# A change to a kernel

A Trainium2 kernel in Tile. Each change is traced through the code before it is run; then its result is given, and at the end why.

## The inputs

From the reference program:

~~~python
D_MODEL = 2048
BATCH = 1
SEQ = 256
DEPTH = 2
CHUNK = 64
Q_BLOCK = 128
CONV_DIM = D_MODEL
CONV_WIDTH = 31
N_HEADS = 16
QK_NOPE = 128
QK_ROPE = 64
QK_HEAD = QK_NOPE + QK_ROPE
V_HEAD = 128
MLA_DIM = N_HEADS * V_HEAD
Q_LORA = 512
KV_LORA = 512
ROPE_THETA = 10000.0
EPS = 1e-6
IN_SIZES = (CONV_DIM, CONV_DIM, CONV_DIM, Q_LORA, KV_LORA, QK_ROPE, MLA_DIM, D_MODEL, D_MODEL)
IN_DIM = 3 * CONV_DIM + Q_LORA + KV_LORA + QK_ROPE + MLA_DIM + 2 * D_MODEL
kernel_name = "hybrid_conformer_mla_gated_merge"
_drawn_inputs = setup_inputs
def setup_inputs(seed: int = 0) -> dict:
    key = jax.random.key(seed)
    ks = jax.random.split(key, 24)
    f32 = jnp.float32
    def nrm(k, shape, scale):
        return jax.random.normal(k, shape, f32) * scale
    def gain(k, shape):
        return 1.0 + 0.02 * jax.random.normal(k, shape, f32)
    x = jax.random.normal(ks[0], (BATCH, SEQ, D_MODEL), f32)
    offsets = jax.random.randint(ks[1], (BATCH, 1), 0, 1024, dtype=jnp.int32)
    positions = offsets + jnp.arange(SEQ, dtype=jnp.int32)[None, :]
    return {
        "x": x,
        "positions": positions,
        "norm_g": gain(ks[2], (DEPTH, D_MODEL)),
        "w_in": nrm(ks[3], (DEPTH, D_MODEL, IN_DIM), D_MODEL ** -0.5),
        "conv_w": nrm(ks[4], (DEPTH, CONV_WIDTH, CONV_DIM), CONV_WIDTH ** -0.5),
        "conv_b": nrm(ks[5], (DEPTH, CONV_DIM), 0.02),
        "conv_ln_g": gain(ks[6], (DEPTH, CONV_DIM)),
        "conv_ln_b": nrm(ks[7], (DEPTH, CONV_DIM), 0.02),
        "q_a_g": gain(ks[8], (DEPTH, Q_LORA)),
        "w_uq": nrm(ks[9], (DEPTH, Q_LORA, N_HEADS * QK_HEAD), Q_LORA ** -0.5),
        "kv_a_g": gain(ks[10], (DEPTH, KV_LORA)),
        "w_ukv": nrm(ks[11], (DEPTH, KV_LORA, N_HEADS * (QK_NOPE + V_HEAD)), KV_LORA ** -0.5),
        "q_norm_g": gain(ks[12], (DEPTH, QK_HEAD)),
        "k_norm_g": gain(ks[13], (DEPTH, QK_HEAD)),
        "w_proj_conv": nrm(ks[14], (DEPTH, CONV_DIM, D_MODEL), CONV_DIM ** -0.5),
        "w_proj_mla": nrm(ks[15], (DEPTH, MLA_DIM, D_MODEL), MLA_DIM ** -0.5),
        "w_out": nrm(ks[16], (DEPTH, D_MODEL, D_MODEL), D_MODEL ** -0.5),
    }
def setup_inputs(seed=0):
    import zlib
    import numpy as np
    out = dict(_drawn_inputs(seed))
    spreads = {}
    factors = {'norm_g': 6.338,
     'conv_b': 4.653,
     'conv_ln_g': 8.0,
     'conv_ln_b': 8.0,
     'q_a_g': 8.0,
     'kv_a_g': 8.0,
     'q_norm_g': 8.0,
     'k_norm_g': 8.0}
    for name, (base, spread) in spreads.items():
        noise = np.random.default_rng([zlib.crc32(name.encode()), seed]).standard_normal(out[name].shape)
        drawn = base * np.exp(spread * noise) if base else spread * noise
        out[name] = __import__('jax').numpy.asarray(drawn.astype(out[name].dtype))
    for name, factor in factors.items():
        out[name] = (out[name] * factor).astype(out[name].dtype)
    return out
~~~

## The kernel

This version passes the check below.

~~~python
from collections import deque
from contextlib import ExitStack
import numpy as np
import concourse.bass as bass
import concourse.tile as tile
from concourse import mybir
from concourse._compat import with_exitstack
from concourse.masks import make_identity
F32 = mybir.dt.float32
F32R = mybir.dt.float32r
I32 = mybir.dt.int32
AF = mybir.ActivationFunctionType
ALU = mybir.AluOpType
AX = mybir.AxisListType
PSUM = bass.MemoryType.PSUM
P = 128
T = 2
SEQ = 256
D = 2048
NCT = D // P
DEPTH = 2
CONV_W = 31
PAD = CONV_W - 1
N_HEADS = 16
NOPE = 128
ROPE = 64
HALF = ROPE // 2
QK = NOPE + ROPE
VH = 128
LORA = 512
DOWN = 2 * LORA + ROPE
NPAIR = N_HEADS // 2
CHUNK = 64
EPS = 1e-6
MASKED = -3.0e38
RSQRT_SEED = float(0x5F3759DF)
O_A, O_GLU, O_CGATE = 0, D, 2 * D
O_DOWN = 3 * D
O_MGATE = O_DOWN + DOWN
O_GCONV = O_MGATE + D
O_GMLA = O_GCONV + D
DOWN_BLOCKS = ((0, 384), (384, 384), (768, 320))
C_CB, C_LG, C_LB, C_QG, C_KG, C_CW = 0, 16, 32, 48, 49, 50
C_N = C_CW + NCT * CONV_W
R_QA, R_KVA, R_QR, R_KR, R_N = 0, LORA, 2 * LORA, 2 * LORA + ROPE, 2 * LORA + 2 * ROPE
KG = 4
KS = 2
N_WARM = 9
SUMS_AFTER = 2
REVOLUTION_PIECES = 6
def revolution_pieces():
    from fractions import Fraction
    pi = Fraction(
        "3.14159265358979323846264338327950288419716939937510582097494459230781640628620899"
    )
    rest, out = 1 / (2 * pi), []
    for i in range(REVOLUTION_PIECES):
        unit = Fraction(1, 1 << (12 * (i + 1)))
        n = int(rest / unit)
        out.append(float(n * unit))
        rest -= n * unit
    return out
def blocks_of_layer():
    s = {"win": [], "wuq": [], "wukv": [], "wpc": [], "wpm": [], "wo": []}
    for _, n in DOWN_BLOCKS:
        s["win"].append(n)
    s["win"] += [512] * 24
    s["wuq"] = [2 * QK] * NPAIR
    s["wukv"] = [2 * (NOPE + VH)] * NPAIR
    for w in ("wpc", "wpm", "wo"):
        s[w] = [512] * 4
    return s
@with_exitstack
def trunk(ctx: ExitStack, tc: tile.TileContext, xT, x, g_in, pos, win, wuq, wukv, wpc, wpm, wo, cst, rows, invf, out):
    nc = tc.nc
    pool = lambda name, bufs, **kw: ctx.enter_context(tc.tile_pool(name=name, bufs=bufs, **kw))
    const = pool("const", 1)
    layer_c = pool("layer_c", 1)
    raw_p = pool("raw", 3)
    split_p = pool("split", 3)
    big = pool("big", 6)
    uv_p = pool("uv", 9)
    work = pool("work", 1)
    work2 = pool("work2", 2)
    wide_p = pool("wide", 4)
    small = pool("small", 2)
    dram = pool("dram", 1, space=bass.MemoryType.DRAM)
    acc_p = pool("acc", 4, space=PSUM)
    tp_p = pool("tp", 2, space=PSUM)
    s_p = pool("s", 1, space=PSUM)
    x1_dram = dram.tile([T, P, D], F32, name="x1_dram")
    streams = {"win": (win, 16), "wuq": (wuq, 4), "wukv": (wukv, 4), "wpc": (wpc, 16), "wpm": (wpm, 16), "wo": (wo, 16)}
    taken = {}
    pieces, splits = [], []
    def plan(layer, stream):
        ap, nk = streams[stream]
        i, at = taken.get((layer, stream), (0, 0))
        n = blocks_of_layer()[stream][i]
        mine = []
        for g in range(nk // KG):
            size = P * KG * n
            pieces.append((ap[layer, at : at + size].rearrange("(p k c) -> p k c", p=P, k=KG), n))
            at += size
            for h in range(KG // KS):
                splits.append((len(pieces) - 1, h, n))
                mine.append(len(splits) - 1)
        taken[layer, stream] = (i + 1, at)
        return nk, n, mine
    plans = []
    for l in range(DEPTH):
        order = [("down", i, "win") for i in range(len(DOWN_BLOCKS))] + [("glu", 0, "win")]
        for b in range(NPAIR):
            order += [("uq", b, "wuq"), ("ukv", b, "wukv")]
            if b + 1 < 8:
                order.append(("glu", b + 1, "win"))
        for kind, s in (("mgate", "win"), ("gmla", "win"), ("pmla", "wpm"), ("gconv", "win"), ("cgate", "win"), ("pconv", "wpc"), ("wout", "wo")):
            order += [(kind, i, s) for i in range(4)]
        plans.append([(k, i, plan(l, s)) for k, i, s in order])
    loaded, done = {}, {}
    LOAD_AHEAD, SPLIT_AHEAD = 2, 2
    SPLIT_SOONER = 100
    def load(i):
        if i >= len(pieces) or i in loaded:
            return
        ap, n = pieces[i]
        t = raw_p.tile([P, KG, n], F32, tag="raw", name=f"raw{i}")
        step = KS if i == 0 else KG
        for k in range(0, KG, step):
            if i == 0:
                load_x(k // step)
            nc.sync.dma_start(t[:, k : k + step, :], ap[:, k : k + step, :])
        loaded[i] = t
    def split(i):
        if i >= len(splits) or i in done:
            return
        piece, h, n = splits[i]
        load(piece)
        r = loaded[piece][:, h * KS : (h + 1) * KS, :]
        hi = split_p.tile([P, KS, n], F32R, tag="hi", name=f"hi{i}")
        lo = split_p.tile([P, KS, n], F32R, tag="lo", name=f"lo{i}")
        with tc.high_priority(offset=SPLIT_SOONER):
            nc.scalar.copy(hi, r)
            nc.vector.tensor_sub(lo, r, hi.bitcast(F32))
        done[i] = hi, lo
        for a in range(1, LOAD_AHEAD + 1):
            load(piece + a)
    attn, fill = deque(), deque()
    budget = {"fill": 0.0, "rate": 0.0}
    def background():
        if attn:
            attn.popleft()()
        budget["fill"] = min(budget["fill"] + budget["rate"], 4.0)
        while fill and budget["fill"] > 0:
            cost, f = fill.popleft()
            budget["fill"] -= cost
            f()
    def drain(q):
        while q:
            f = q.popleft()
            (f[1] if isinstance(f, tuple) else f)()
    def product(planned, stat, evacuate):
        nk, n, mine = planned
        pts = [acc_p.tile([P, 512], F32, tag="acc", name=f"acc{mine[0]}_{t}") for t in range(T)]
        for j, i in enumerate(mine):
            for a in range(SPLIT_AHEAD + 1):
                split(i + a)
            hi, lo = done[i]
            for t in range(T):
                for kk in range(KS):
                    k = j * KS + kk
                    sh, sl = stat(k, t)
                    first, last = k == 0, k == nk - 1
                    nc.tensor.matmul(pts[t][:, :n], sh, hi[:, kk, :], start=first, stop=False)
                    nc.tensor.matmul(pts[t][:, :n], sh, lo[:, kk, :], start=False, stop=False)
                    nc.tensor.matmul(pts[t][:, :n], sl, hi[:, kk, :], start=False, stop=last)
            if j < len(mine) - 1:
                background()
        for t in range(T):
            evacuate(t, pts[t][:, :n])
        background()
    def stat_of(hi, lo):
        return lambda k, t: (hi[:, k, t * P : (t + 1) * P], lo[:, k, t * P : (t + 1) * P])
    def rsqrt(y, ms):
        shape = list(ms.shape)
        t = (wide_p if shape[-1] > 8 else work).tile(shape, F32, tag="w" if shape[-1] > 8 else f"rsq{shape[-1]}", name="rsq_t")
        yi, ti = y.bitcast(I32), t.bitcast(I32)
        nc.vector.tensor_scalar(ti, ms.bitcast(I32), 1, None, op0=ALU.logical_shift_right)
        nc.vector.tensor_scalar(yi, ti, -1.0, RSQRT_SEED, op0=ALU.mult, op1=ALU.add)
        for _ in range(3):
            nc.vector.tensor_mul(t, y, y)
            nc.vector.scalar_tensor_tensor(t, t, -0.5, ms, op0=ALU.mult, op1=ALU.mult)
            nc.vector.scalar_tensor_tensor(y, t, 1.5, y, op0=ALU.add, op1=ALU.mult)
    def rms_factor(out_ap, sums, n):
        ms = small.tile(list(sums.shape), F32, tag=f"ms{sums.shape[-1]}", name="ms")
        nc.vector.tensor_scalar(ms, sums, 1.0 / n, EPS, op0=ALU.mult, op1=ALU.add)
        rsqrt(out_ap, ms)
    ident = const.tile([P, P], F32, name="ident")
    make_identity(nc, ident)
    ones = const.tile([P, P], F32, name="ones")
    nc.vector.memset(ones, 1.0 / D)
    cos2 = const.tile([P, T, 2, HALF], F32, name="cos2")
    sin2 = const.tile([P, T, 2, HALF], F32, name="sin2")
    zeros = work.tile([P, 512], F32R, tag="junk", name="zeros")
    nc.vector.memset(zeros.bitcast(F32), 0.0)
    nc.scalar.copy(sin2[:, 0, 0, :], ones[:, :HALF])
    warm = tp_p.tile([P, 512], F32, tag="tp", name="warm")
    for i in range(N_WARM):
        nc.tensor.matmul(warm, zeros[:, :P], zeros, start=i == 0, stop=i == N_WARM - 1)
    gains = const.tile([P, DEPTH, NCT], F32, name="gains")
    nc.sync.dma_start(gains, g_in)
    x_in = big.tile([P, NCT, SEQ], F32, tag="big", name="x_in")
    x_chunks = [(0, 2), (2, 4), (4, 8), (8, 12), (12, 16)]
    def load_x(i):
        a, b = x_chunks[i]
        nc.sync.dma_start(x_in[:, a:b, :], xT[:, a:b, :])
    def rope_tables():
        n = T * HALF
        invf_t = const.tile([P, HALF], F32, name="invf_t")
        nc.gpsimd.dma_start(invf_t, invf.partition_broadcast(P))
        pos_t = const.tile([P, T], I32, name="pos_t")
        nc.gpsimd.dma_start(pos_t, pos)
        posf = const.tile([P, T], F32, name="posf")
        nc.vector.tensor_copy(posf, pos_t)
        ang = const.tile([P, T, HALF], F32, name="ang")
        for t in range(T):
            nc.vector.tensor_scalar(ang[:, t, :], invf_t, posf[:, t : t + 1], None, op0=ALU.mult)
        ah = const.tile([P, T, HALF], F32R, name="ang_hi")
        nc.vector.tensor_copy(ah, ang)
        al = const.tile([P, T, HALF], F32, name="ang_lo")
        nc.vector.tensor_sub(al, ang, ah.bitcast(F32))
        turn = const.tile([P, T, HALF], F32, name="turn")
        whole = const.tile([P, T, HALF], F32, name="whole")
        frac = const.tile([P, T, HALF], F32, name="frac")
        big_half = 1.5 * 2.0**23
        def reduce_to(dst, src, scale):
            nc.vector.tensor_scalar(whole, src, scale, big_half, op0=ALU.mult, op1=ALU.add)
            nc.vector.tensor_scalar(whole, whole, -big_half, None, op0=ALU.add)
            nc.vector.scalar_tensor_tensor(dst, src, scale, whole, op0=ALU.mult, op1=ALU.subtract)
        first = True
        for piece in revolution_pieces():
            for a in (ah.bitcast(F32), al):
                reduce_to(turn if first else frac, a, piece)
                if not first:
                    nc.vector.tensor_add(turn, turn, frac)
                first = False
        for dst, shift in ((sin2, 0.0), (cos2, 0.25)):
            nc.vector.tensor_scalar(frac, turn, shift, None, op0=ALU.add)
            reduce_to(ang, frac, 1.0)
            for h in range(2):
                nc.scalar.activation(dst[:, :, h, :], ang, AF.Sin, scale=2.0 * np.pi)
    rinv_x = const.tile([P, T], F32, name="rinv_x")
    ss_x = const.tile([P, T, 4], F32, name="ss_x")
    def sum_x():
        tot = small.tile([P, T], F32, tag="totx", name="totx")
        nc.vector.reduce_sum(tot, ss_x, axis=AX.X)
        rms_factor(rinv_x, tot, D)
    h_hi = big.tile([P, NCT, SEQ], F32R, tag="big", name="h_hi")
    h_lo = big.tile([P, NCT, SEQ], F32R, tag="big", name="h_lo")
    load(0)
    for i in range(2, len(x_chunks)):
        load_x(i)
        if i < len(x_chunks) - 1:
            load(i - 1)
    consts = []
    for l in range(DEPTH):
        c = const.tile([P, C_N], F32, name=f"cst{l}")
        consts.append(c)
    for c in range(NCT):
        g = gains[:, 0, c : c + 1]
        nc.scalar.activation(h_hi[:, c, :], x_in[:, c, :], AF.Copy, scale=g)
        nc.vector.scalar_tensor_tensor(
            h_lo[:, c, :], x_in[:, c, :], g, h_hi[:, c, :].bitcast(F32), op0=ALU.mult, op1=ALU.subtract
        )
    def first_sums(t, c):
        xt = wide_p.tile([P, 512], F32, tag="w", name="xres")
        nc.sync.dma_start(xt, x[t, :, c * 512 : (c + 1) * 512])
        junk = work.tile([P, 512], F32, tag="junk", name="junk")
        nc.scalar.activation(junk, xt, AF.Square, accum_out=ss_x[:, t, c : c + 1])
    for l in range(DEPTH):
        last_layer = l == DEPTH - 1
        C = consts[l]
        col = lambda base, i=0, C=C: C[:, base + i : base + i + 1]
        planned = plans[l]
        down_row = big.tile([P, T * DOWN + R_N], F32, tag="big", name=f"down{l}")
        down = down_row[:, : T * DOWN].rearrange("p (t n) -> p t n", t=T)
        row = down_row[:, T * DOWN :]
        nc.sync.dma_start(row, rows[l].partition_broadcast(P))
        nc.sync.dma_start(C, cst[l])
        qkc = big.tile([P, 2, 8, SEQ], F32R, tag="big", name=f"qkc{l}")
        ss_d = small.tile([P, 3, T], F32, tag="ss_d", name="ss_d")
        r_d = small.tile([P, 2, T], F32, tag="r_d", name="r_d")
        kpe = layer_c.tile([P, T, ROPE], F32, tag="kpe", name="kpe")
        ccq = layer_c.tile([P, T, ROPE], F32, tag="ccq", name="ccq")
        ssq_t = layer_c.tile([P, T, ROPE], F32, tag="ssq_t", name="ssq_t")
        gqk = layer_c.tile([P, 1], F32, tag="gqk", name="gqk")
        def down_evac(i, t, ps, down=down):
            at, n = DOWN_BLOCKS[i]
            nc.scalar.activation(down[:, t, at : at + n], ps, AF.Copy, scale=rinv_x[:, t : t + 1])
        def down_after(down=down, qkc=qkc, ss_d=ss_d, r_d=r_d, kpe=kpe, ccq=ccq, ssq_t=ssq_t, gqk=gqk, row=row, C=C):
            for t in range(T):
                for i, (a, n) in enumerate(((0, LORA), (LORA, LORA), (2 * LORA, ROPE))):
                    junk = work.tile([P, 512], F32, tag="junk", name="junk")
                    nc.scalar.activation(junk[:, :n], down[:, t, a : a + n], AF.Square, accum_out=ss_d[:, i, t : t + 1])
            rms_factor(r_d.rearrange("p a t -> p (a t)"), ss_d[:, 0:2, :].rearrange("p a t -> p (a t)"), LORA)
            for i in range(2):
                for t in range(T):
                    d = down[:, t, i * LORA : (i + 1) * LORA]
                    nc.vector.scalar_tensor_tensor(
                        d, d, r_d[:, i, t : t + 1], row[:, i * LORA : (i + 1) * LORA], op0=ALU.mult, op1=ALU.mult
                    )
            for c in range(0, 8, 2):
                tp = tp_p.tile([P, 2, SEQ], F32, tag="tp", name="tp_d")
                for j in range(2):
                    for t in range(T):
                        nc.tensor.transpose(
                            tp[:, j, t * P : (t + 1) * P], down[:, t, (c + j) * P : (c + j + 1) * P], ident
                        )
                nc.scalar.copy(qkc[:, 0, c : c + 2, :], tp)
                nc.vector.tensor_sub(qkc[:, 1, c : c + 2, :], tp, qkc[:, 0, c : c + 2, :].bitcast(F32))
            def gained(dst, table, base):
                g = row[:, base : base + ROPE].unsqueeze(1).broadcast_to([P, T, ROPE])
                nc.vector.tensor_mul(dst, table.rearrange("p t h d -> p t (h d)"), g)
            gained(ccq, cos2, R_KR)
            gained(ssq_t, sin2, R_KR)
            ka = work.tile([P, T, ROPE], F32, tag="qa", name="ka")
            kb = work.tile([P, T, ROPE], F32, tag="qb", name="kb")
            kp = down[:, :, 2 * LORA :]
            nc.vector.tensor_mul(ka, kp, ccq)
            nc.vector.tensor_mul(kb, kp, ssq_t)
            nc.vector.tensor_sub(kpe[:, :, :HALF], ka[:, :, :HALF], kb[:, :, HALF:])
            nc.vector.tensor_add(kpe[:, :, HALF:], kb[:, :, :HALF], ka[:, :, HALF:])
            gained(ccq, cos2, R_QR)
            gained(ssq_t, sin2, R_QR)
            nc.vector.tensor_mul(gqk, C[:, C_QG : C_QG + 1], C[:, C_KG : C_KG + 1])
        qk_t = big.tile([P, 14 * SEQ], F32R, tag="big", name=f"qk_t{l}")
        nope_t = qk_t[:, : 8 * SEQ].rearrange("p (i h s) -> p i h s", i=4, h=2)
        rope_t = qk_t[:, 8 * SEQ : 12 * SEQ].rearrange("p (i h s) -> p i h s", i=2, h=2)
        rope_l = qk_t[:, 12 * SEQ :].rearrange("p (h s) -> p h s", h=2)
        nc.gpsimd.memset(rope_l.bitcast(F32), 0.0)
        pv = big.tile([P, 3584], F32R, tag="big", name=f"pv{l}")
        pt_h, pt_l = (pv[:, i * 768 : (i + 1) * 768].rearrange("p (h q) -> p h q", h=2) for i in range(2))
        v_split = [
            [pv[:, 1536 + i * 512 : 2048 + i * 512].rearrange("p (t h d) -> p t h d", t=T, h=2) for i in (2 * j, 2 * j + 1)]
            for j in range(2)
        ]
        o_sb = big.tile([P, N_HEADS, SEQ], F32, tag="big", name=f"o_sb{l}")
        rinv = layer_c.tile([P, T, N_HEADS], F32, tag="rinv", name="rinv")
        pairs = {}
        def pair_of(b, pairs=pairs, v_split=v_split):
            if b not in pairs:
                pairs[b] = dict(
                    q=work2.tile([P, T, 2, QK], F32, tag="q", name="q"),
                    k=work2.tile([P, T, 2, NOPE], F32, tag="k", name="k"),
                    r=work2.tile([P, 2, T, 2, ROPE], F32, tag="r", name="r"),
                    vh=v_split[b % 2][0],
                    vl=v_split[b % 2][1],
                    ss=small.tile([P, 2, T, 2], F32, tag="ss_p", name="ss_p"),
                )
            return pairs[b]
        def uq_evac(b, t, ps, pair_of=pair_of):
            p = pair_of(b)
            nc.scalar.copy(p["q"][:, t].rearrange("p h d -> p (h d)"), ps)
            for h in range(2):
                junk = work.tile([P, 512], F32, tag="junk", name="junk")
                nc.scalar.activation(
                    junk[:, :QK], ps[:, h * QK : (h + 1) * QK], AF.Square, accum_out=p["ss"][:, 0, t, h : h + 1]
                )
        def ukv_evac(b, t, ps, pair_of=pair_of):
            p = pair_of(b)
            v = ps.rearrange("p (h a d) -> p h a d", h=2, a=2)
            nc.scalar.copy(p["vh"][:, t], v[:, :, 1, :])
            nc.vector.tensor_sub(p["vl"][:, t], v[:, :, 1, :], p["vh"][:, t].bitcast(F32))
            nc.scalar.copy(p["k"][:, t], v[:, :, 0, :])
            for h in range(2):
                junk = work.tile([P, 512], F32, tag="junk", name="junk")
                nc.scalar.activation(junk[:, :NOPE], v[:, h, 0, :], AF.Square, accum_out=p["ss"][:, 1, t, h : h + 1])
        def attention(b, pair_of=pair_of, ss_d=ss_d, kpe=kpe, ccq=ccq, ssq_t=ssq_t, gqk=gqk, nope_t=nope_t, rope_t=rope_t, rope_l=rope_l, o_sb=o_sb, pt_h=pt_h, pt_l=pt_l, rinv=rinv):
            p = pair_of(b)
            st = {}
            def stats():
                ss, q, k = p["ss"], p["q"], p["k"]
                nc.vector.tensor_add(ss[:, 1], ss[:, 1], ss_d[:, 2, :].unsqueeze(2).broadcast_to([P, T, 2]))
                r = small.tile([P, 2, T, 2], F32, tag="r_p", name="r_p")
                flat = lambda a: a.rearrange("p a t h -> p (a t h)")
                rms_factor(flat(r), flat(ss), QK)
                rs = small.tile([P, T, 2], F32, tag="rs_p", name="rs_p")
                nc.vector.tensor_scalar(rs, r[:, 0], float(QK**-0.5), None, op0=ALU.mult)
                st["rs"] = rs
                rk = r[:, 1].unsqueeze(3)
                nc.vector.tensor_mul(k, k, rk.broadcast_to([P, T, 2, NOPE]))
                nc.vector.tensor_mul(
                    p["r"][:, 1], kpe.unsqueeze(2).broadcast_to([P, T, 2, ROPE]), rk.broadcast_to([P, T, 2, ROPE])
                )
                qr = q[:, :, :, NOPE:]
                qa = work.tile([P, T, 2, ROPE], F32, tag="qa", name="qa")
                qb = work.tile([P, T, 2, ROPE], F32, tag="qb", name="qb")
                nc.vector.tensor_mul(qa, qr, ccq.unsqueeze(2).broadcast_to([P, T, 2, ROPE]))
                nc.vector.tensor_mul(qb, qr, ssq_t.unsqueeze(2).broadcast_to([P, T, 2, ROPE]))
                qr = p["r"][:, 0]
                nc.vector.tensor_sub(qr[:, :, :, :HALF], qa[:, :, :, :HALF], qb[:, :, :, HALF:])
                nc.vector.tensor_add(qr[:, :, :, HALF:], qb[:, :, :, :HALF], qa[:, :, :, HALF:])
            halves = (slice(0, ROPE), slice(ROPE, 2 * ROPE))
            def turn_nope(which):
                src = p["qk"[which]]
                tp = tp_p.tile([P, 2, SEQ], F32, tag="tp", name="tp_qk")
                for h in range(2):
                    for t in range(T):
                        nc.tensor.transpose(tp[:, h, t * P : (t + 1) * P], src[:, t, h, :NOPE], ident)
                hi, lo = nope_t[:, 2 * which], nope_t[:, 2 * which + 1]
                if which == 0:
                    nc.scalar.activation(hi, tp, AF.Copy, scale=gqk)
                    nc.vector.scalar_tensor_tensor(lo, tp, gqk, hi.bitcast(F32), op0=ALU.mult, op1=ALU.subtract)
                else:
                    nc.scalar.copy(hi, tp)
                    nc.vector.tensor_sub(lo, tp, hi.bitcast(F32))
            def turn_rope(which):
                src = p["r"][:, which]
                tp = tp_p.tile([P, SEQ], F32, tag="tp", name="tp_rope")
                for t in range(T):
                    nc.tensor.transpose(tp[:, t * P : (t + 1) * P], src[:, t].rearrange("p h d -> p (h d)"), ident)
                for h in range(2):
                    own, other = halves[h], halves[1 - h]
                    nc.scalar.copy(rope_t[own, which, h, :], tp[own])
                    if which == 0:
                        nc.vector.tensor_sub(rope_t[other, 0, h, :], tp[own], rope_t[own, 0, h, :].bitcast(F32))
                    else:
                        nc.scalar.copy(rope_t[other, 1, h, :], tp[own])
                        nc.vector.tensor_sub(rope_l[own, h, :], tp[own], rope_t[own, 1, h, :].bitcast(F32))
            def scores():
                s0 = s_p.tile([P, 2, P], F32, tag="s0", name="s0")
                s1 = s_p.tile([P, 2, SEQ], F32, tag="s1", name="s1")
                for t, s, nkeys in ((0, s0, P), (1, s1, SEQ)):
                    qs, ks = slice(t * P, (t + 1) * P), slice(0, nkeys)
                    for h in range(2):
                        terms = [
                            (rope_t[:, 0, h, qs], rope_t[:, 1, h, ks]),
                            (nope_t[:, 0, h, qs], nope_t[:, 2, h, ks]),
                            (nope_t[:, 0, h, qs], nope_t[:, 3, h, ks]),
                            (nope_t[:, 1, h, qs], nope_t[:, 2, h, ks]),
                            (rope_t[:, 0, h, qs], rope_l[:, h, ks]),
                        ]
                        for n, (qa, ka) in enumerate(terms):
                            nc.tensor.matmul(s[:, h, :], qa, ka, start=n == 0, stop=n == len(terms) - 1)
                    nc.vector.memset(s[:CHUNK, :, nkeys - CHUNK :], MASKED)
                nb = small.tile([P, T, 2], F32, tag="nb", name="nb")
                nc.vector.tensor_reduce(nb[:, 0], s0, axis=AX.X, op=ALU.max, negate=True)
                nc.vector.tensor_reduce(nb[:, 1], s1, axis=AX.X, op=ALU.max, negate=True)
                nc.vector.tensor_mul(nb, nb, st["rs"])
                pr = work.tile([P, 2 * P + 2 * SEQ], F32, tag="pr", name="pr")
                sums = small.tile([P, T, 2], F32, tag="sums", name="sums")
                at = 0
                st["pr"] = []
                for t, s, nkeys in ((0, s0, P), (1, s1, SEQ)):
                    for h in range(2):
                        dst = pr[:, at : at + nkeys]
                        nc.scalar.activation(
                            dst, s[:, h, :], AF.Exp,
                            bias=nb[:, t, h : h + 1], scale=st["rs"][:, t, h : h + 1],
                            accum_out=sums[:, t, h : h + 1],
                        )
                        st["pr"].append(dst)
                        at += nkeys
                nc.vector.reciprocal(rinv[:, :, 2 * b : 2 * b + 2], sums)
            def turn_p():
                pr = st["pr"]
                tp0 = tp_p.tile([P, 2, SEQ], F32, tag="tp", name="tp_p0")
                tp1 = tp_p.tile([P, 2, P], F32, tag="tp", name="tp_p1")
                for h in range(2):
                    nc.tensor.transpose(tp0[:, h, :P], pr[h], ident)
                for h in range(2):
                    nc.tensor.transpose(tp0[:, h, P:], pr[2 + h][:, :P], ident)
                for h in range(2):
                    nc.tensor.transpose(tp1[:, h, :], pr[2 + h][:, P:], ident)
                for dst, src in ((slice(0, SEQ), tp0), (slice(SEQ, SEQ + P), tp1)):
                    nc.scalar.copy(pt_h[:, :, dst], src)
                    nc.vector.tensor_sub(pt_l[:, :, dst], src, pt_h[:, :, dst].bitcast(F32))
            def values():
                o_ps = tp_p.tile([P, 2, SEQ], F32, tag="tp", name="o_ps")
                pt, v = (pt_h, pt_l), (p["vh"], p["vl"])
                for h in range(2):
                    todo = [(0, 0, 0), (1, 0, 0), (1, 1, 0), (1, 0, 1), (0, 1, 0), (0, 0, 1)]
                    for n, (kt, i, j) in enumerate(todo):
                        queries = slice(0, SEQ) if kt == 0 else slice(SEQ, SEQ + P)
                        nc.tensor.matmul(
                            o_ps[:, h, kt * P :], v[j][:, kt, h, :], pt[i][:, h, queries],
                            start=n == 0, stop=n == len(todo) - 1,
                        )
                nc.scalar.copy(o_sb[:, 2 * b : 2 * b + 2, :], o_ps)
                pairs.pop(b)
            attn.append(stats)
            for turn in (turn_rope, turn_nope):
                for which in range(2):
                    attn.append(lambda turn=turn, which=which: turn(which))
            attn.extend((scores, turn_p, values))
        us, vs = {}, {}
        s1 = layer_c.tile([P, SEQ], F32, tag="s1c", name="s1c")
        glu_tp = {}
        def glu_evac(b, t, ps, us=us, glu_tp=glu_tp):
            r = rinv_x[:, t : t + 1]
            su = wide_p.tile([P, 2, 256], F32, tag="w", name="su")
            sg, u = su[:, 0], su[:, 1]
            nc.scalar.activation(sg, ps[:, 256:], AF.Sigmoid, scale=r)
            nc.vector.scalar_tensor_tensor(u, ps[:, :256], r, sg, op0=ALU.mult, op1=ALU.mult)
            if t == 0:
                glu_tp[b] = tp_p.tile([P, 2, SEQ], F32, tag="tp", name="tp_u")
            for j in range(2):
                nc.tensor.transpose(glu_tp[b][:, j, t * P : (t + 1) * P], u[:, j * P : (j + 1) * P], ident)
            if t == T - 1:
                ut = uv_p.tile([P, 2, PAD + SEQ], F32, tag="uv", name="u_t")
                nc.gpsimd.memset(ut[:, :, :PAD], 0.0)
                nc.scalar.copy(ut[:, :, PAD:], glu_tp.pop(b))
                us[b] = ut
        def conv(b, us=us, vs=vs, s1=s1, C=C):
            def tap(k):
                if k == 0:
                    vs[b] = uv_p.tile([P, 2, PAD + SEQ], F32, tag="uv", name="v_t")
                u, v = us[b], vs[b]
                for j in range(2):
                    ct = 2 * b + j
                    w = C[:, C_CW + ct * CONV_W + k : C_CW + ct * CONV_W + k + 1]
                    dst, src = v[:, j, :SEQ], u[:, j, k : k + SEQ]
                    if k == 0:
                        i = nc.vector.tensor_scalar(
                            dst, src, w, C[:, C_CB + ct : C_CB + ct + 1], op0=ALU.mult, op1=ALU.add
                        )
                    else:
                        i = nc.vector.scalar_tensor_tensor(dst, src, w, dst, op0=ALU.mult, op1=ALU.add)
                    tc.keep_in_program_order(i)
                if k == CONV_W - 1:
                    for j in range(2):
                        if b == 0 and j == 0:
                            nc.vector.tensor_copy(s1, v[:, j, :SEQ])
                        else:
                            nc.vector.tensor_add(s1, s1, v[:, j, :SEQ])
                    us.pop(b)
            for k in range(CONV_W):
                fill.append((0.7, lambda k=k: tap(k)))
        def layernorm(vs=vs, s1=s1, C=C):
            s2 = work2.tile([P, 2, SEQ], F32, tag="k", name="s2")
            stats = work2.tile([P, 3, SEQ], F32, tag="q", name="ln_stats")
            mu_sb, ms, rstd = (stats[:, i] for i in range(3))
            wide = lambda a: a.unsqueeze(1).broadcast_to([P, 2, SEQ])
            def mean():
                mu = tp_p.tile([P, SEQ], F32, tag="tp", name="mu")
                nc.tensor.matmul(mu, ones, s1, start=True, stop=True)
                nc.vector.tensor_copy(mu_sb, mu)
            def centre(b):
                v = vs[b][:, :, :SEQ]
                nc.vector.tensor_sub(v, v, wide(mu_sb))
                if b == 0:
                    nc.scalar.activation(s2, v, AF.Square)
                else:
                    sq = wide_p.tile([P, 2, SEQ], F32, tag="w", name="sq")
                    nc.scalar.activation(sq, v, AF.Square)
                    nc.vector.tensor_add(s2, s2, sq)
            def var():
                ps = tp_p.tile([P, SEQ], F32, tag="tp", name="var")
                for j in range(2):
                    nc.tensor.matmul(ps, ones, s2[:, j, :], start=j == 0, stop=j == 1)
                nc.vector.tensor_scalar(ms, ps, EPS, None, op0=ALU.add)
                rsqrt(rstd, ms)
            def apply(b):
                v = vs[b][:, :, :SEQ]
                nc.vector.tensor_mul(v, v, wide(rstd))
                for j in range(2):
                    ct = 2 * b + j
                    nc.scalar.activation(
                        v[:, j, :], v[:, j, :], AF.Silu,
                        bias=C[:, C_LB + ct : C_LB + ct + 1], scale=C[:, C_LG + ct : C_LG + ct + 1],
                    )
            fill.append((0.8, mean))
            for b in range(8):
                fill.append((1.2, lambda b=b: centre(b)))
            fill.append((4.5, var))
            for b in range(8):
                fill.append((0.7, lambda b=b: apply(b)))
        keep = {}
        def four(evac_src, dst_hi, dst_lo, c, t):
            tp = tp_p.tile([P, 4, P], F32, tag="tp", name="tp4")
            for j in range(4):
                nc.tensor.transpose(tp[:, j, :], evac_src[:, j * P : (j + 1) * P], ident)
            sl = (slice(None), slice(4 * c, 4 * c + 4), slice(t * P, (t + 1) * P))
            nc.scalar.copy(dst_hi[sl], tp)
            nc.vector.tensor_sub(dst_lo[sl], tp, dst_hi[sl].bitcast(F32))
        def mgate_evac(c, t, ps, keep=keep, o_sb=o_sb, rinv=rinv):
            if c == 0 and t == 0:
                keep["o"] = [big.tile([P, NCT, SEQ], F32R, tag="big", name=f"oT{i}") for i in range(2)]
            g = wide_p.tile([P, 4, P], F32, tag="w", name="gate")
            heads = slice(4 * c, 4 * c + 4)
            nc.scalar.activation(g, ps.rearrange("p (h d) -> p h d", h=4), AF.Silu, scale=rinv_x[:, t : t + 1])
            nc.vector.tensor_mul(g, g, rinv[:, t, heads].unsqueeze(2).broadcast_to([P, 4, P]))
            tp = tp_p.tile([P, 4, P], F32, tag="tp", name="tp_mg")
            for j in range(4):
                nc.tensor.transpose(tp[:, j, :], g[:, j, :], ident)
            z = o_sb[:, heads, t * P : (t + 1) * P]
            nc.vector.tensor_mul(z, tp, z)
            if t == T - 1:
                hi, lo = (a[:, heads, :] for a in keep["o"])
                nc.scalar.copy(hi, o_sb[:, heads, :])
                nc.vector.tensor_sub(lo, o_sb[:, heads, :], hi.bitcast(F32))
        def gmla_evac(c, t, ps, keep=keep):
            if c == 0 and t == 0:
                keep["ym"] = big.tile([P, T, D], F32, tag="big", name="ym")
            nc.scalar.activation(keep["ym"][:, t, c * 512 : (c + 1) * 512], ps, AF.Sigmoid, scale=rinv_x[:, t : t + 1])
        def pmla_evac(c, t, ps, keep=keep):
            y = keep["ym"][:, t, c * 512 : (c + 1) * 512]
            nc.vector.tensor_mul(y, ps, y)
        def gconv_evac(c, t, ps, keep=keep):
            if c == 0 and t == 0:
                keep["sc"] = big.tile([P, T, D], F32, tag="big", name="sc")
            nc.scalar.activation(keep["sc"][:, t, c * 512 : (c + 1) * 512], ps, AF.Sigmoid, scale=rinv_x[:, t : t + 1])
        def cgate_evac(c, t, ps, keep=keep, vs=vs):
            if c == 0 and t == 0:
                keep["yc"] = [big.tile([P, NCT, SEQ], F32R, tag="big", name=f"ycT{i}") for i in range(2)]
            g = wide_p.tile([P, 512], F32, tag="w", name="gate")
            nc.scalar.activation(g, ps, AF.Silu, scale=rinv_x[:, t : t + 1])
            tp = tp_p.tile([P, 4, P], F32, tag="tp", name="tp_cg")
            for j in range(4):
                nc.tensor.transpose(tp[:, j, :], g[:, j * P : (j + 1) * P], ident)
            for i in range(2):
                v = vs[2 * c + i][:, :, t * P : (t + 1) * P]
                nc.vector.tensor_mul(v, tp[:, 2 * i : 2 * i + 2, :], v)
            if t == T - 1:
                hi, lo = keep["yc"]
                for b in (2 * c, 2 * c + 1):
                    v = vs[b][:, :, :SEQ]
                    nc.scalar.copy(hi[:, 2 * b : 2 * b + 2, :], v)
                    nc.vector.tensor_sub(lo[:, 2 * b : 2 * b + 2, :], v, hi[:, 2 * b : 2 * b + 2, :].bitcast(F32))
        def pconv_evac(c, t, ps, keep=keep):
            if c == 0 and t == 0:
                keep["y"] = [big.tile([P, NCT, SEQ], F32R, tag="big", name=f"yT{i}") for i in range(2)]
            blk = slice(c * 512, (c + 1) * 512)
            g = wide_p.tile([P, 512], F32, tag="w", name="gate")
            nc.vector.tensor_mul(g, ps, keep["sc"][:, t, blk])
            nc.vector.tensor_add(g, g, keep["ym"][:, t, blk])
            four(g, *keep["y"], c, t)
        def wout_evac(c, t, ps, keep=keep, l=l, last_layer=last_layer):
            blk = slice(c * 512, (c + 1) * 512)
            xt = wide_p.tile([P, 512], F32, tag="w", name="xres")
            nc.gpsimd.dma_start(xt, (x if l == 0 else x1_dram)[t, :, blk])
            nc.vector.tensor_add(xt, ps, xt)
            if last_layer:
                nc.sync.dma_start(out[t, :, blk], xt)
                return
            nc.gpsimd.dma_start(x1_dram[t, :, blk], xt)
            if c == 0 and t == 0:
                keep["h"] = [big.tile([P, NCT, SEQ], F32R, tag="big", name=f"hT{i}") for i in range(2)]
            junk = work.tile([P, 512], F32, tag="junk", name="junk")
            nc.scalar.activation(junk, xt, AF.Square, accum_out=ss_x[:, t, c : c + 1])
            tp = tp_p.tile([P, 4, P], F32, tag="tp", name="tp_h")
            for j in range(4):
                nc.tensor.transpose(tp[:, j, :], xt[:, j * P : (j + 1) * P], ident)
            hi, lo = keep["h"]
            for j in range(4):
                ct = 4 * c + j
                g = gains[:, l + 1, ct : ct + 1]
                a = hi[:, ct, t * P : (t + 1) * P]
                nc.scalar.activation(a, tp[:, j, :], AF.Copy, scale=g)
                nc.vector.scalar_tensor_tensor(
                    lo[:, ct, t * P : (t + 1) * P], tp[:, j, :], g, a.bitcast(F32), op0=ALU.mult, op1=ALU.subtract
                )
        for kind, i, pl in planned:
            if kind == "down":
                if l == 0 and i == 0:
                    attn.extend([lambda: None] * SUMS_AFTER)
                    for t in range(T):
                        for c in range(0, 4, 2):
                            attn.append(lambda t=t, c=c: (first_sums(t, c), first_sums(t, c + 1)))
                    attn.append(sum_x)
                elif i == 0:
                    sum_x()
                product(pl, stat_of(h_hi, h_lo), lambda t, ps, i=i: down_evac(i, t, ps))
                if l == 0 and i == 0:
                    rope_tables()
                if i == len(DOWN_BLOCKS) - 1:
                    down_after()
            elif kind == "glu":
                budget["rate"] = 0.6
                product(pl, stat_of(h_hi, h_lo), lambda t, ps, i=i: glu_evac(i, t, ps))
                conv(i)
            elif kind == "uq":
                product(pl, lambda k, t: (qkc[:, 0, k, t * P : (t + 1) * P], qkc[:, 1, k, t * P : (t + 1) * P]),
                        lambda t, ps, i=i: uq_evac(i, t, ps))
            elif kind == "ukv":
                product(pl, lambda k, t: (qkc[:, 0, 4 + k, t * P : (t + 1) * P], qkc[:, 1, 4 + k, t * P : (t + 1) * P]),
                        lambda t, ps, i=i: ukv_evac(i, t, ps))
                attention(i)
                if i == NPAIR - 1:
                    layernorm()
            elif kind == "mgate":
                budget["rate"] = 1.2
                if i == 3:
                    drain(attn)
                product(pl, stat_of(h_hi, h_lo), lambda t, ps, i=i: mgate_evac(i, t, ps))
            elif kind == "gmla":
                product(pl, stat_of(h_hi, h_lo), lambda t, ps, i=i: gmla_evac(i, t, ps))
            elif kind == "pmla":
                product(pl, stat_of(*keep["o"]), lambda t, ps, i=i: pmla_evac(i, t, ps))
            elif kind == "gconv":
                product(pl, stat_of(h_hi, h_lo), lambda t, ps, i=i: gconv_evac(i, t, ps))
            elif kind == "cgate":
                if i == 0:
                    drain(fill)
                product(pl, stat_of(h_hi, h_lo), lambda t, ps, i=i: cgate_evac(i, t, ps))
            elif kind == "pconv":
                product(pl, stat_of(*keep["yc"]), lambda t, ps, i=i: pconv_evac(i, t, ps))
            else:
                product(pl, stat_of(*keep["y"]), lambda t, ps, i=i: wout_evac(i, t, ps))
        if not last_layer:
            h_hi, h_lo = keep["h"]
def _blocked(w, widths):
    k, at, out = w.shape[0] // (KG * P), 0, []
    for n in widths:
        b = w[:, at : at + n].reshape(k, KG, P, n).transpose(0, 2, 1, 3)
        out.append(b.reshape(-1))
        at += n
    return np.concatenate(out)
def _columns():
    cols = [np.arange(O_DOWN, O_DOWN + DOWN)]
    for b in range(8):
        cols += [np.arange(O_A + 256 * b, O_A + 256 * (b + 1)), np.arange(O_GLU + 256 * b, O_GLU + 256 * (b + 1))]
    for o in (O_MGATE, O_GMLA, O_GCONV, O_CGATE):
        cols.append(np.arange(o, o + D))
    return np.concatenate(cols)
def _layout(inp):
    f = lambda n: np.asarray(inp[n])
    bl = blocks_of_layer()
    cols = _columns()
    x = f("x").reshape(SEQ, D)
    pc = lambda v: v.reshape(NCT, P).T
    cst = np.zeros((DEPTH, P, C_N), np.float32)
    rows = np.zeros((DEPTH, R_N), np.float32)
    for l in range(DEPTH):
        for at, n in ((C_CB, "conv_b"), (C_LG, "conv_ln_g"), (C_LB, "conv_ln_b")):
            cst[l, :, at : at + NCT] = pc(f(n)[l])
        for at, n in ((C_QG, "q_norm_g"), (C_KG, "k_norm_g")):
            cst[l, :, at] = f(n)[l, :NOPE]
        cst[l, :, C_CW:] = f("conv_w")[l].reshape(CONV_W, NCT, P).transpose(2, 1, 0).reshape(P, -1)
        rows[l] = np.concatenate([f("q_a_g")[l], f("kv_a_g")[l], f("q_norm_g")[l, NOPE:], f("k_norm_g")[l, NOPE:]])
    invf = (10000.0 ** (-(np.arange(0, ROPE, 2).astype(np.float64) / ROPE))).astype(np.float32)
    both = lambda n, s: np.stack([_blocked(f(n)[l], bl[s]) for l in range(DEPTH)])
    return {
        "xT": np.ascontiguousarray(x.reshape(SEQ, NCT, P).transpose(2, 1, 0)),
        "x": x.reshape(T, P, D),
        "g": np.ascontiguousarray(f("norm_g").reshape(DEPTH, NCT, P).transpose(2, 0, 1)),
        "pos": np.ascontiguousarray(f("positions").reshape(T, P).T),
        "win": np.stack([_blocked(f("w_in")[l][:, cols], bl["win"]) for l in range(DEPTH)]),
        "wuq": both("w_uq", "wuq"),
        "wukv": both("w_ukv", "wukv"),
        "wpc": both("w_proj_conv", "wpc"),
        "wpm": both("w_proj_mla", "wpm"),
        "wo": both("w_out", "wo"),
        "cst": cst,
        "rows": rows,
        "invf": invf,
    }
def kernel(**inputs):
    import concourse.bacc as _bacc
    from concourse.bass_utils import run_bass_kernel_spmd as _run
    nc = _bacc.Bacc("TRN2", target_bir_lowering=False, num_devices=1)
    arrays, args = {}, []
    for name, a in _layout(inputs).items():
        a = np.ascontiguousarray(a)
        arrays[f"in_{name}"] = a
        args.append(nc.dram_tensor(f"in_{name}", a.shape, mybir.dt.from_np(a.dtype), kind="ExternalInput").ap())
    args.append(nc.dram_tensor("out_0", (T, P, D), F32, kind="ExternalOutput").ap())
    with tile.TileContext(nc, schedule_with_timeline_sim=True) as tc:
        trunk(tc, *args)
    r = _run(nc, [arrays], core_ids=[0])
    return r.results[0]["out_0"].reshape(1, SEQ, D)
~~~

## The check

Each version is built for the chip and then run in the instruction-level simulator with its race detector on. The run must end, and the outputs must be finite and agree with the reference within bounds. A version can fail by a data race, a semaphore race, a deadlock, NaN or inf, wrong values, a read of memory that it has not written, or a refusal by the build. The simulator fills memory that was never written with NaN and refuses most reads of bytes that still belong to an earlier tile. Tile gives a tile its slot at its first write; tiles of one tag take their slots in the order in which the code first writes them, while other ready work may be reordered; a deadlock over slots is found when the kernel is built.

## Change 1, to the kernel above

~~~diff
--- before.py
+++ after.py
@@ -46,7 +46,7 @@
 KG = 4
 KS = 2
 N_WARM = 9
-SUMS_AFTER = 2
+SUMS_AFTER = 3
 REVOLUTION_PIECES = 6
 def revolution_pieces():
     from fractions import Fraction
@@ -273,7 +273,7 @@
         )
     def first_sums(t, c):
         xt = wide_p.tile([P, 512], F32, tag="w", name="xres")
-        nc.sync.dma_start(xt, x[t, :, c * 512 : (c + 1) * 512])
+        tc.keep_in_program_order(nc.sync.dma_start(xt, x[t, :, c * 512 : (c + 1) * 512]))
         junk = work.tile([P, 512], F32, tag="junk", name="junk")
         nc.scalar.activation(junk, xt, AF.Square, accum_out=ss_x[:, t, c : c + 1])
     for l in range(DEPTH):
@@ -284,8 +284,9 @@
         down_row = big.tile([P, T * DOWN + R_N], F32, tag="big", name=f"down{l}")
         down = down_row[:, : T * DOWN].rearrange("p (t n) -> p t n", t=T)
         row = down_row[:, T * DOWN :]
-        nc.sync.dma_start(row, rows[l].partition_broadcast(P))
-        nc.sync.dma_start(C, cst[l])
+        def load_consts(row=row, C=C, l=l):
+            tc.keep_in_program_order(nc.sync.dma_start(row, rows[l].partition_broadcast(P)))
+            tc.keep_in_program_order(nc.sync.dma_start(C, cst[l]))
         qkc = big.tile([P, 2, 8, SEQ], F32R, tag="big", name=f"qkc{l}")
         ss_d = small.tile([P, 3, T], F32, tag="ss_d", name="ss_d")
         r_d = small.tile([P, 2, T], F32, tag="r_d", name="r_d")
@@ -669,6 +670,8 @@
                     attn.append(sum_x)
                 elif i == 0:
                     sum_x()
+                elif i == 1:
+                    load_consts()
                 product(pl, stat_of(h_hi, h_lo), lambda t, ps, i=i: down_evac(i, t, ps))
                 if l == 0 and i == 0:
                     rope_tables()
~~~

### Trace

1. The hunks, in order.
- `SUMS_AFTER` 2 to 3: one more empty entry at the head of `attn`; touches when `first_sums` and `sum_x` are traced, so `ss_x` and `rinv_x`.
- `first_sums`: the load of `xt` (pool `wide`, tag `w`) is wrapped in `tc.keep_in_program_order`.
- The loads of `row` (tail of `down_row`, tag `big`) and `C` (`cst{l}`) move into `load_consts`, also wrapped.
- `load_consts()` is called at `kind == "down"`, `i == 1`.

2. Shape of the first product. `plan` for `win` has `nk = 16`, so `nk // KG = 4` pieces and `KG // KS = 2` splits each: `len(mine) = 8`. `background()` is called under `if j < len(mine) - 1:`, that is after j = 0 to 6, seven calls. Then come `for t in range(T): evacuate(t, pts[t][:, :n])` and one last `background()`. Each call does a single `attn.popleft()()`.

3. Contents of `attn` at l = 0, i = 0. `attn.extend([lambda: None] * SUMS_AFTER)`, then t in (0, 1) times c in (0, 2), four entries, then `attn.append(sum_x)`. In the passing version that is 2 + 4 + 1 = 7 entries, matching the seven calls: `sum_x` is traced after j = 6, ahead of the evacuations. The constant 2 fits exactly.

4. The same with 3. There are 8 entries.
- Calls 1 to 3 (j = 0, 1, 2): empty lambdas.
- Call 4 (j = 3): t = 0, c = 0 and 1.
- Call 5 (j = 4): t = 0, c = 2 and 3.
- Call 6 (j = 5): t = 1, c = 0 and 1.
- Call 7 (j = 6): t = 1, c = 2 and 3.
- j = 7: no call, since 7 < 7 is false.
- Then `evacuate(0, ...)` and `evacuate(1, ...)`.
- Call 8: `sum_x`.

5. Does anything write `rinv_x` before the evacuation reads it? `down_evac` reads it: `nc.scalar.activation(down[:, t, at : at + n], ps, AF.Copy, scale=rinv_x[:, t : t + 1])`. The only writer is `rms_factor(rinv_x, tot, D)` inside `sum_x`, whose `rsqrt` first writes `yi`. The `elif i == 0: sum_x()` branch runs only for l = 1, because l = 0 takes the `if`. No `drain(attn)` stands between the matmuls and the evacuations. The two `down_evac` instructions of block 0 are therefore traced before any write to `rinv_x`. Tile builds its dependencies from the access history in trace order, so the read has no producer to wait on, and the later write in `sum_x` is ordered behind it as write-after-read.

6. What that read meets. `rinv_x = const.tile([P, T], F32, name="rinv_x")` has a tag of its own in a pool with `bufs=1`, so no earlier tile of that tag has filled it. The first access is a read of 128 × 1 fp32 that nothing has written. A tile gets its slot at its first write, so this read either is reported as a read of unwritten memory or the build objects to it; the Trainium skill does not say which. If neither stops it, the NaN fill scales `down[:, t, 0:384]`, which feeds the Square into `ss_d`, `r_d`, `qkc` and every query, and the output is NaN.

7. `load_consts`, readers. `row` is first read in `down_after` (`row[:, i * LORA : (i + 1) * LORA]`), called at `i == len(DOWN_BLOCKS) - 1`, i = 2. `C` is first read there too (`gqk`), then in `conv`. The call at i = 1 precedes both, in each layer, and the defaults `row=row, C=C, l=l` bind the right layer's tiles.

8. Slot order in tag `big` (6 slots). `down_row` is now first written by `down_evac` of block 0 instead of by the `row` load. Layer 0 order stays `x_in`, `h_hi`, `h_lo`, `down0`; `qkc` is first written in `down_after`, still later. Layer 1: `hT0`, `hT1`, `down1`, `qkc1`, unchanged. The order of first writes is the same, so no new slot cycle arises there.

9. The pinned loads on the sync queue. Each `xt` load waits for one of four `w` slots, freed by the Square on ScalarE, which needs only its own load and `junk`. Those Squares do not depend on later weight loads, so the pin closes no cycle. The `row` load needs `down_row`'s slot, which the evacuations traced before it have taken.

10. Weighing. Steps 7 to 9 close on their lines. Steps 4 and 5 give a fault on every schedule: the first `down_evac` reads `rinv_x` before `sum_x` writes it, in the first product of layer 0. The forecast is a read of never-written memory at that activation, with a refusal at build time or NaN downstream as the less likely reports.

Verdict before the run: it reads memory that it has not written, or goes out of bounds (chance of passing: 2 in 100).

### Result

The version read memory that it had not written, or went out of bounds.

~~~text
RuntimeError: Attempt to read data for sbuf tensor rinv_x_122 (id: 13) accessed memory that's uninitialized
~~~

## Trying a fix

Steps 4 to 6 found this fault: the uninitialized `rinv_x_122` is `rinv_x`, read by `down_evac` before `sum_x` is traced at the eighth call. A repair must trace `sum_x` by call seven; joining it to the last `first_sums` entry keeps `SUMS_AFTER = 3`.

~~~diff
--- before.py
+++ after.py
@@ -668,5 +668,6 @@
                         for c in range(0, 4, 2):
                             attn.append(lambda t=t, c=c: (first_sums(t, c), first_sums(t, c + 1)))
-                    attn.append(sum_x)
+                    tail = attn.pop()
+                    attn.append(lambda tail=tail: (tail(), sum_x()))
                 elif i == 0:
                     sum_x()
~~~

The queue now has 3 + 4 = 7 entries, so `sum_x` follows the last squares and precedes both evacuations. One order changed that step 8 missed: the `rope_l` memset now first writes `qk_t` before `down_row` is written. Six `big` slots still hold both, and later tiles wait only on tiles whose last uses come earlier, so no cycle appears. The pinned sync loads remain the main risk, a small one. Chance of passing: 87 in 100.

The patched version passed the check.

The run confirms that the patch cures the fault in the simulator; the patched version was not run on a chip. The loads and squares stay at calls 4 to 7, and `sum_x` gives up its own call. "A repair must trace `sum_x` by call seven" is too strict: anywhere before `evacuate(0, ...)` and after the squares would do. The count has no spare call, so `SUMS_AFTER = 4` would bring the fault back. The pinned loads passed only together with the rest.

## Why change 1 failed

The deciding rule is Tile's: the producer must be traced before its reader, since Tile takes dependencies from the access history in trace order. Before the change `sum_x` fell on the last call ahead of the evacuations, an exact fit that no line enforced.

A chip would be harmed too (not run): the code puts the write after the read, so `down[:, t, 0:384]` would be scaled by whatever those bytes held.

The trace in hindsight. The forecast was right, and steps 4 and 5 decided it. Step 8 was false: it missed `nc.gpsimd.memset(rope_l.bitcast(F32), 0.0)`, which first writes `qk_t` (tag `big`) before the loop over `planned`. The `row` load used to come before that memset; with the load moved, `qk_t` is first written before `down_row` in each layer, so the order of first writes did change. Step 10 was therefore false where it says that steps 7 to 9 close on their lines. The patched version has the same new order and built without a deadlock. The result settles the doubt in step 6: the kernel built, and the simulator stopped at the read instead of passing NaN on. Step 9 rested partly on scheduler behaviour that is not printed (what `keep_in_program_order` pins); the patched version keeps those lines and built without a deadlock, which settles it for that version.

To carry over. When a producer is traced from a queue, count the pops before its first consumer against the producer's place in the queue, whatever changed either count.
